# A change to a kernel

A Trainium2 kernel in raw Bass for eight cores. Each change is traced through the code before it is run; then its result is given, and at the end why.

## The inputs

From the reference program:

~~~python
D_MODEL = 1024
BATCH = 1
SEQ = 2048
DEPTH = 1
N_META = 16
GRID_W = 64
D_ATTN = D_MODEL // 2
N_HEADS = 8
N_KV_HEADS = 2
HEAD_DIM = D_ATTN // N_HEADS
KV_GROUP = N_HEADS // N_KV_HEADS
D_KV = N_KV_HEADS * HEAD_DIM
ROPE_AXIS_PAIRS = HEAD_DIM // 4
ROPE_THETA = 10000.0
Q_BLOCK = 128
D_POOL = D_MODEL // 2
POOL_WINDOWS = (2, 4, 8, 16)
N_POOL_GROUPS = len(POOL_WINDOWS)
POOL_GROUP = D_POOL // N_POOL_GROUPS
D_MIX = D_ATTN + D_POOL
D_IN = D_ATTN + 2 * D_KV + D_POOL
D_FF = -(-8 * D_MODEL // (3 * 256)) * 256
EPS = 1e-6
kernel_name = "hybrid_gqa_axialrope_multiscale_pool_swiglu"
_drawn_inputs = setup_inputs
def setup_inputs(seed: int = 0) -> dict:
    key = jax.random.key(seed)
    ks = jax.random.split(key, 14)
    f32 = jnp.float32
    def gain(k, shape):
        return 1.0 + 0.05 * jax.random.normal(k, shape, f32)
    return {
        "x": jax.random.normal(ks[0], (BATCH, SEQ, D_MODEL), f32),
        "meta_tokens": jax.random.normal(ks[1], (N_META, D_MODEL), f32),
        "norm_mix": gain(ks[2], (DEPTH, D_MODEL)),
        "w_in": jax.random.normal(ks[3], (DEPTH, D_MODEL, D_IN), f32) * D_MODEL ** -0.5,
        "q_norm": gain(ks[4], (DEPTH, HEAD_DIM)),
        "k_norm": gain(ks[5], (DEPTH, HEAD_DIM)),
        "attn_out_norm": gain(ks[6], (DEPTH, D_ATTN)),
        "w_pool": jax.random.normal(ks[7], (DEPTH, N_POOL_GROUPS, POOL_GROUP, POOL_GROUP), f32) * POOL_GROUP ** -0.5,
        "pool_scale": gain(ks[8], (DEPTH, D_POOL)),
        "w_out": jax.random.normal(ks[9], (DEPTH, D_MIX, D_MODEL), f32) * D_MIX ** -0.5,
        "norm_ffn": gain(ks[10], (DEPTH, D_MODEL)),
        "w_ffn_in": jax.random.normal(ks[11], (DEPTH, D_MODEL, 2 * D_FF), f32) * D_MODEL ** -0.5,
        "w_ffn_down": jax.random.normal(ks[12], (DEPTH, D_FF, D_MODEL), f32) * D_FF ** -0.5,
        "norm_final": gain(ks[13], (D_MODEL,)),
    }
def setup_inputs(seed=0):
    import zlib
    import numpy as np
    out = dict(_drawn_inputs(seed))
    spreads = {}
    factors = {}
    for name, (base, spread) in spreads.items():
        noise = np.random.default_rng([zlib.crc32(name.encode()), seed]).standard_normal(out[name].shape)
        drawn = base * np.exp(spread * noise) if base else spread * noise
        out[name] = __import__('jax').numpy.asarray(drawn.astype(out[name].dtype))
    for name, factor in factors.items():
        out[name] = (out[name] * factor).astype(out[name].dtype)
    return out
~~~

## The kernel

This version passes the check below. Parts that the changes do not touch are left out, as marked.

~~~python
from contextlib import ExitStack
from functools import partial
import numpy as np
import concourse.bass as bass
import concourse.mybir as mybir
F32 = mybir.dt.float32
F32R = mybir.dt.float32r
ACT = mybir.ActivationFunctionType
ALU = mybir.AluOpType
AX = mybir.AxisListType
CORES = 8
P = 128
D = 1024
SEQ = 2048
META = 16
GRID_W = 64
HEADS, KV, HD = 8, 2, 64
HG = HEADS // KV
DA = HEADS * HD
DKV = KV * HD
DP = 512
GROUPS = 4
# ... lines 23 to 26 left out
L = META + SEQ
KT = D // P
OWN = SEQ // CORES
HALO = max(WINDOWS) // 2
EXT = META + 2 * HALO
XO = OWN + EXT
UW = OWN + 2 * HALO
CT = OWN // P
REST = CORES - 1
NT = SEQ // P
NKT = NT + 1
PAIRS = CORES + 1
# ... lines 39 to 47 left out
    return pe.matmul(out, st_lo, mv_hi, start=False, stop=stop)
class Shared:
    pass
def project(nc, m, a, sem, sb):
    ident, ones, eps, ps = m.ident, m.ones, m.eps, m.ps
# ... lines 53 to 58 stand in the diff
    x_raw = m.w_raw[:].rearrange("p (s h) n -> p s (h n)", s=X_PAIRS).rearrange("p s (k n) -> p s k n", k=KT)
    wkv_raw = m.q_raw[:].rearrange("p a h n -> p (a h n)")[:, 0:KT * 2 * DKV].rearrange("p (k n) -> p k n", k=KT)
    w_hi = [m.k_st[:, i // 2, SEQ // 2 + i % 2 * DA:SEQ // 2 + (i % 2 + 1) * DA] for i in range(W_RING)]
    w_lo = [m.v_lo[:, i // 2, 8 * (i % 2):8 * (i % 2) + 8].rearrange("p t n -> p (t n)") for i in range(W_RING)]
    o_room = m.o_sb[:].rearrange("p a n -> p (a n)")
    k_tok = o_room[:, 0:2 * CT * DKV].rearrange("p (s t g n) -> p s t g n", s=2, t=CT, g=KV)
    t2 = o_room[:, 2 * CT * DKV:3 * CT * DKV]
# ... lines 66 to 70 left out
    wkv_hi = sb("wkv_hi", [P, KT, 2 * DKV], F32R)
    wkv_lo = sb("wkv_lo", [P, KT, 2 * DKV], F32R)
    xo_hi = sb("xo_hi", [P, KT, XO], F32R)
    xo_lo = sb("xo_lo", [P, KT, XO], F32R)
    q_rot = sb("q_rot", [P, CT, DA])
    q_other = o_room[:, 0:DA]
# ... lines 77 to 93 stand in the diff
    tok_in = [sem(f"p_tok_in{j}") for j in range(T_RING)]
    w_in = [sem(f"p_w_in{j}") for j in range(W_RAW)]
    u_in = [sem(f"p_u_in{j}") for j in range(2)]
    xo_hi_done, xo_lo_done = sem("p_xo_hi_done"), sem("p_xo_lo_done")
    wkv_hi_done, wkv_lo_done = sem("p_wkv_hi_done"), sem("p_wkv_lo_done")
# ... lines 99 to 106 left out
    q_rotated, v_hi_done = sem("p_q_rotated"), sem("p_v_hi_done")
    q_eps_done = sem("p_q_eps_done")
    q_sq_done, q_ssh_done, q_head_sd, q_turn_done, q_post = (sem("p_q_sq_done"), sem("p_q_ssh_done"), sem("p_q_head_sd"),
                                                             sem("p_q_turn_done"), sem("p_q_post"))
    diag_done, rsb_done, rsb_copied = sem("p_diag_done"), sem("p_rsb_done"), sem("p_rsb_copied")
# ... lines 112 to 122 stand in the diff
        return sum(len(tiles(j)) for j in range(i + 1))
    def width(t):
        return P if t < NT else EXT
    def rows(i):
        return META if i == 1 else P
# ... lines 128 to 130 left out
    def own(t):
        return t < CT or t == NT
# ... lines 133 to 148 left out
        before, after = OWN + META, OWN + META + HALO
        return ((HALO, 0, OWN), (0, before, HALO), (HALO + OWN, after, HALO))
    def wait_u_low(eng, k):
        if k in U_POOL:
            eng.wait_ge(u_pool_lo, U_POOL.index(k) + 1)
        else:
            eng.wait_ge(u_lo_done, k + 1 - sum(c < k for c in U_POOL))
    def sync(sp):
        half = KT // 2
        def load_tokens(n):
            t, r = TILES[n], width(TILES[n])
            if n >= T_RING:
                sp.wait_ge(ss_done, n - T_RING + 1)
            sp.dma_start(x_tok[0:r, n % T_RING, :], a["x_tok"][t * P:t * P + r]).then_inc(tok_in[n % T_RING], 16)
        def load_x(c):
            if c in (2, 3):
                sp.wait_ge(w_lo_done, (c - 1) * W_RAW // 2)
# ... lines 166 to 171 stand in the diff
                sp.dma_start(u_raw[:, k, :], a["w_qu"][KT + k]).then_inc(u_in[h], 16)
        sp.dma_start(g_in[:], a["norm_mix"]).then_inc(g_in_in, 16)
        for i, g in enumerate(("q_norm", "k_norm")):
            sp.dma_start(g_row[:, i * HD:(i + 1) * HD], a[g].unsqueeze(0)).then_inc(g_row_in, 16)
        for i in range(OWN_PARTS):
            sp.dma_start(part(m.x_own, i), part(a["x_own"], i)).then_inc(own_in[i], 16)
            for w in range(PART * i, PART * (i + 1)):
# ... lines 179 to 200 stand in the diff
            act.wait_ge(own_in[i], 16)
            split_hi(act, part(xo_hi, i), part(m.x_own, i)).then_inc(xo_hi_done, 1)
        def split_w(w):
            act.wait_ge(w_in[w], 16)
            if w >= W_RING:
                act.wait_ge(w_used, w - W_RING + 1)
            split_hi(act, w_hi[w % W_RING], w_raw[:, w, :], g_in[:, w:w + 1]).then_inc(w_hi_done, 1)
        def split_u(k):
            act.wait_ge(u_in[2 * k // KT], 16 * KT // 2)
            act.wait_ge(kv_done, NKT - CT if k < KT // 2 else NKT)
            if k in U_POOL:
                act.wait_ge(u_gained, U_POOL.index(k) + 1)
                split_hi(act, u_place(m.rounded, k), u_raw[:, k, :]).then_inc(u_hi_done, 1)
            else:
                split_hi(act, u_place(m.rounded, k), u_raw[:, k, :], g_in[:, k:k + 1]).then_inc(u_hi_done, 1)
# ... lines 216 to 224 left out
        def square(n):
            r, x = width(TILES[n]), x_tok[:, n % T_RING, :]
            act.wait_ge(tok_in[n % T_RING], 16 * (n // T_RING + 1))
            act.activation(x[0:r], x[0:r], ACT.Square, accum_out=ss[0:r, n:n + 1]).then_inc(ss_done, 1)
        def deviations(i):
            n0, n1, r = tiles_until(i) - len(tiles(i)), tiles_until(i), width(tiles(i)[0])
            act.wait_ge(ss_done, n1)
            act.activation(sd[0:r, n0:n1], ss[0:r, n0:n1], ACT.Sqrt, scale=1.0 / D, bias=eps[0:r]).then_inc(sd_done, 1)
        def key_square(i):
            n, r = len(tiles(i)), rows(i)
            act.wait_ge(kv_done, tiles_until(i))
            if i:
                act.wait_ge(ssh_done, i)
            n0 = tiles_until(i) - n
            both = ps[0:r, i % KV_RING, :].rearrange("p (t s g n) -> p t s g n", t=CT, s=2, g=KV)
            if i >= V_ACT:
                act.wait_ge(rs_done, i + 1)
                for j in range(n):
                    act.activation(m.v_hi[0:r, :, tiles(i)[j], 0:HD], both[:, j, 1], ACT.Copy,
                                   scale=rs[0:r, n0 + j:n0 + j + 1]).then_inc(v_hi_done, 1)
            act.wait_ge(sd_done, i + 1)
            act.activation(k_sq[0:r, 0:n, :, HD:], sd[0:r, n0:n0 + n].unsqueeze(2).unsqueeze(3).broadcast_to([r, n, KV, 1]),
                           ACT.Square, scale=(HD * EPS) ** 0.5)
            act.activation(k_sq[0:r, 0:n, :, 0:HD], both[:, 0:n, 0], ACT.Square).then_inc(k_sq_done, 1)
        def head_norm(i):
            n, r = len(tiles(i)), rows(i)
            act.wait_ge(ssh_done, i + 1)
            act.activation(sdh[0:r, 0:n], ssh[0:r, 0:n], ACT.Sqrt, scale=1.0 / HD).then_inc(head_sd, 1)
        def key_hi(i):
            w = keys(i).stop - keys(i).start
            act.wait_ge(kt_done, i + 1)
            split_hi(act, m.k_st[0:HD, :, keys(i)],
                     ps[0:HD, KTURN, :].rearrange("p (g n) -> p g n", g=KV)[:, :, 0:w]).then_inc(k_hi_done, 1)
# ... lines 258 to 260 left out
        def query_eps():
            act.wait_ge(sd_done, 1)
            act.activation(q_sq[:, :, :, HD:], sd[:, 0:CT].unsqueeze(2).unsqueeze(3).broadcast_to([P, CT, HEADS, 1]), ACT.Square,
# ... lines 264 to 279 left out
        split(CT + 1)
        square(0)
        square(1)
        deviations(0)
        query_eps()
# ... lines 285 to 300 stand in the diff
            if i + 1 < PAIRS:
                split(tiles(i + 1)[1])
# ... lines 303 to 333 stand in the diff
            act.copy(m.u_sb[:, :, u0:u0 + n], ps[:, U:U + GROUPS, c0:c0 + n]).then_inc(u_copied, 1)
    def vector(dve, chunk_maximum, tail_maximum):
        steps = [0]
        def link(ins):
            steps[0] += 1
            ins.then_inc(dve_step, 1)
            dve.wait_ge(dve_step, steps[0])
# ... lines 341 to 343 left out
        def split_w(w):
            dve.wait_ge(w_hi_done, w + 1)
            dve.scalar_tensor_tensor(w_lo[w % W_RING], w_raw[:, w, :], g_in[:, w:w + 1], w_hi[w % W_RING].bitcast(F32),
                                     ALU.mult, ALU.subtract).then_inc(w_lo_done, 1)
        def split_u(k):
            dve.wait_ge(u_hi_done, k + 1)
            dve.scalar_tensor_tensor(u_place(x_low, k), u_raw[:, k, :], g_in[:, k:k + 1], u_place(m.rounded, k).bitcast(F32),
                                     ALU.mult, ALU.subtract).then_inc(u_lo_done, 1)
        def split_kv(k):
            dve.wait_ge(wkv_hi_done, k + 1)
            dve.scalar_tensor_tensor(wkv_lo[:, k, :], wkv_raw[:, k, :], g_in[:, k:k + 1], wkv_hi[:, k, :].bitcast(F32),
                                     ALU.mult, ALU.subtract).then_inc(wkv_lo_done, 1)
        def norms(i):
            n0, n1, r = tiles_until(i) - len(tiles(i)), tiles_until(i), width(tiles(i)[0])
            dve.wait_ge(sd_done, i + 1)
# ... lines 359 to 369 stand in the diff
            n, r, t0, n0 = len(tiles(i)), rows(i), tiles(i)[0], tiles_until(i) - len(tiles(i))
            both = ps[0:r, i % KV_RING, :].rearrange("p (t s g n) -> p t s g n", t=CT, s=2, g=KV)
            k, v = both[:, 0:n, 0], both[:, 0:n, 1]
            whole = lambda x: x[0:r, 0:n * DKV].rearrange("p (t g n) -> p t g n", t=n, g=KV)
            dve.wait_ge(rs_done, i + 1)
            dve.wait_ge(k_sq_done, i + 1)
            dve.tensor_reduce(ssh[0:r, 0:n], k_sq[0:r, 0:n], AX.X, ALU.add).then_inc(ssh_done, 1)
            if i < V_ACT:
                for j in range(n):
                    last = dve.tensor_scalar(m.v_hi[0:r, :, t0 + j, 0:HD], v[:, j], rs[0:r, n0 + j:n0 + j + 1], None, ALU.mult)
                link(last)
            else:
                dve.wait_ge(v_hi_done, CT * (i - V_ACT + 1))
            for j in range(n):
                half = lambda x: x.rearrange("p g (b n) -> p g b n", b=2)
                sin = rope[0:r, n0 + j, HD:].rearrange("p (b n) -> p b n", b=2).unsqueeze(1).broadcast_to([r, KV, 2, HD // 2])
                dve.tensor_tensor(half(whole(t2)[:, j]), turned(k[:, j]), sin, ALU.mult)
            for j in range(n):
                last = dve.scalar_tensor_tensor(m.v_lo[0:r, :, t0 + j], v[:, j], rs[0:r, n0 + j:n0 + j + 1],
                                                m.v_hi[0:r, :, t0 + j, 0:HD].bitcast(F32), ALU.mult, ALU.subtract)
            link(last)
            link(dve.tensor_tensor(k, k, rope[0:r, n0:n0 + n, 0:HD].unsqueeze(2).broadcast_to([r, n, KV, HD]), ALU.mult))
            link(dve.tensor_tensor(k, k, whole(t2), ALU.add))
            dve.wait_ge(head_sd, i + 1)
            link(dve.reciprocal(rsh[0:r, 0:n], sdh[0:r, 0:n]))
            if i >= 2:
                dve.wait_ge(kt_done, i - 1)
            dve.tensor_tensor(k_tok[0:r, i % 2, 0:n], k, rsh[0:r, 0:n].unsqueeze(3).broadcast_to([r, n, KV, HD]),
                              ALU.mult).then_inc(k_post, 1)
        def key_lo(i):
            w = keys(i).stop - keys(i).start
            dve.wait_ge(k_hi_done, i + 1)
            dve.tensor_tensor(m.k_st[HD:P, :, keys(i)], ps[0:HD, KTURN, :].rearrange("p (g n) -> p g n", g=KV)[:, :, 0:w],
                              m.k_st[0:HD, :, keys(i)].bitcast(F32), ALU.subtract).then_inc(k_lo_done, 1)
        def query_rotate(j):
            q = ps[:, Q + j, :].rearrange("p (h n) -> p h n", n=HD)
            whole = lambda x: x.rearrange("p (h n) -> p h n", n=HD)
            half = lambda x: whole(x).rearrange("p h (b n) -> p h b n", b=2)
            dve.wait_ge(q_sq_done, j + 1)
            sin = rope_q[:, j, HD:].rearrange("p (b n) -> p b n", b=2).unsqueeze(1).broadcast_to([P, HEADS, 2, HD // 2])
            link(dve.tensor_tensor(half(q_other), turned(q), sin, ALU.mult))
            link(dve.tensor_tensor(q, q, rope_q[:, j, 0:HD].unsqueeze(1).broadcast_to([P, HEADS, HD]), ALU.mult))
            link(dve.tensor_tensor(whole(q_rot[:, j]), q, whole(q_other), ALU.add))
# ... lines 413 to 415 left out
        def query_reciprocal(j):
            dve.wait_ge(q_head_sd, j + 1)
            dve.reciprocal(rsq[:, j], sdq[:, j]).then_inc(q_turn_done, 1)
# ... lines 419 to 422 left out
        for i in range(OWN_PARTS):
            split_own(i)
            for w in range(PART * i, PART * (i + 1)):
                split_w(w)
# ... lines 427 to 436 stand in the diff
        key_post(0)
        norms(1)
# ... lines 439 to 469 stand in the diff
        def split(t):
# ... lines 471 to 485 stand in the diff
            pool.tensor_scalar(u_raw[:, k, :], u_raw[:, k, :], g_in[:, k:k + 1], None, ALU.mult).then_inc(u_gained, 1)
        def split_u(k):
            pool.wait_ge(u_hi_done, k + 1)
            pool.tensor_tensor(u_place(x_low, k), u_raw[:, k, :], u_place(m.rounded, k).bitcast(F32), ALU.subtract).then_inc(u_pool_lo, 1)
        for t in range(CT, NT):
            split(t)
            if t == CT + 3:
                pool.wait_ge(const_in, 16)
                pool.wait_ge(rs_done, 2)
# ... lines 495 to 508 stand in the diff
        ones_row(0)
        pool.wait_ge(u_used, KT)
        ones_row(1)
        scale_pooling(pool)
    def scale_pooling(pool):
        pool.wait_ge(rsb_copied, 1)
        pool.wait_ge(u_copied, 3)
        for u0, c0, n in u_segments():
            pool.tensor_tensor(m.u_sb[:, :, u0:u0 + n], m.u_sb[:, :, u0:u0 + n],
                               rs_b[:, c0:c0 + n].unsqueeze(1).broadcast_to([P, GROUPS, n]), ALU.mult).then_inc(u_scaled, 1)
        pool.wait_ge(u_scaled, 3)
    def tensor(pe, turn_q, score_tail, first_chunk):
# ... lines 521 to 529 left out
        def pool_input(k):
            wait_u_low(pe, k)
            hi, lo = u_place(m.rounded, k), u_place(x_low, k)
            for f in range(GROUPS):
                c = slice(f * P, (f + 1) * P)
                last = matmul3(pe, ps[:, U + f, 0:XO], hi[:, c], lo[:, c], xo_hi[:, k, :], xo_lo[:, k, :], k == 0, k == KT - 1)
            last.then_inc(u_used, 1)
        def keys_values(i, j):
# ... lines 538 to 543 left out
            for k in range(KT):
                if i == 0 and j == 0:
                    pe.wait_ge(wkv_lo_done, k + 1)
                last = matmul3(pe, ps[0:r, i % KV_RING, j * 2 * DKV:(j + 1) * 2 * DKV], hi[:, k, 0:r], lo[:, k, 0:r],
                               wkv_hi[:, k, :], wkv_lo[:, k, :], k == 0, k == KT - 1)
            last.then_inc(kv_done, 1)
        def turn_keys(i):
# ... lines 551 to 556 left out
            for g in range(KV):
                for j in range(len(tiles(i))):
                    c0 = g * OWN + j * P
                    last = pe.transpose(ps[0:HD, KTURN, c0:c0 + r], k_tok[0:r, i % 2, j, g], ident[0:r, 0:r])
            last.then_inc(kt_done, 1)
        def spread_norms():
            pe.wait_ge(diag_done, 3)
            for t in (0, 1, NT):
                r = width(t)
                last = pe.matmul(ps[:, NORMS, columns(t)], ones[0:r, :], rs_diag[0:r, columns(t)], start=True, stop=True)
# ... lines 567 to 571 left out
        pe.matmul(ps[:, KTURN, 0:2 * HD], ones[0:1, :], g_row, start=True, stop=True).then_inc(g_spread, 1)
        for k in range(KT):
            queries(k)
        for i in range(PAIRS):
            for j in range(len(tiles(i))):
                keys_values(i, j)
            if i == PAIRS - 2:
                pe.wait_ge(k_lo_done, 5)
                first_chunk(0)
                first_chunk(1)
            if i >= 2:
                turn_keys(i - 2)
# ... lines 584 to 590 stand in the diff
                score_tail()
        pe.wait_ge(m.chunk_max, 2)
        for k in range(3):
# ... lines 594 to 609 stand in the diff
def encode(nc, m, a):
    W = HG * P
    ROW = 2 * HD
    HALF = SEQ // 2
    CHUNKS = 2 * HG
# ... lines 615 to 619 left out
    FIRST_BANKS = (4, 6, 0, 2, 0, 2, 0, 2)
    FIRST_MAX, K_ONE_PARTS, K_ONE_AT = 0, (0, 7 * OWN, L), 8
# ... lines 622 to 627 left out
    STEPS = CT * KV
    VALUES, MISC = m.VALUES, 7
    HI = 4
    OUT_PAIRS = KT // 2
    POOL_OUT = (0, 1)
    TILE_AT = {t: w for w, t in enumerate(stream_order())}
# ... lines 634 to 637 left out
    ATTENTION, POOLING = 0, 1
    POOL_CUTS = (3, 4)
    LAST = GROUPS // 2
    with ExitStack() as ctx:
        sem = lambda n: ctx.enter_context(nc.semaphore(n))
        ident, ps, q_raw, eps, ones = m.ident, m.ps, m.q_raw, m.eps, m.ones
# ... lines 644 to 647 left out
        with ExitStack() as attention:
            sb = lambda n, s, d=F32: attention.enter_context(nc.sbuf_tensor(n, s, d))
            k_one = sb("k_one", [HD + 1, KV, L], F32R)
# ... lines 651 to 653 left out
            q_lo = sb("q_lo", [HD + 1, KV, W], F32R)
# ... lines 655 to 715 left out
        def rows(kt):
            return P if kt < NT else META
        def on_pool(n):
            return n % 2 == 0 and n >= POOL_FROM if n < NKT else n % NKT in POOL_AT
# ... lines 720 to 727 left out
        def low(subtract, eng, s, kt):
            n, r = NKT * s + kt, rows(kt)
# ... lines 730 to 745 left out
        def _(sp):
            def load_w(w):
                if w < 2 * OUT_PAIRS:
                    half = POOLING if w < OUT_PAIRS else ATTENTION
                    src = a["w_stream"][pair(w % OUT_PAIRS), :, half * DP:(half + 1) * DP].rearrange("d p n -> p d n")
# ... lines 751 to 753 left out
                sp.dma_start(dst, src).then_inc(m.w_in[w % RAW], 16)
            first_sync(sp)
            for dst, src in ((m.g_mix, "mix_norm"), (m.g_ffn, "norm_ffn"), (m.g_final, "norm_final")):
                sp.dma_start(dst[:], a[src]).then_inc(m.gains_in, 16)
            sp.wait_ge(m.k_post, PAIRS)
            sp.wait_ge(m.u_used, KT)
            sp.dma_start(corr[:], a["corr"]).then_inc(const_in, 16)
            sp.dma_start(wp_raw[:], a["w_pool"].rearrange("g p n -> p g n")).then_inc(const_in, 16)
            sp.wait_ge(m.x_lo_done, NT - CT)
            for k in (KT - 2, KT - 1):
                m.wait_u_low(sp, k)
            for w in range(RAW):
                load_w(w)
            for w in range(RAW, W_TILES):
                wait_cut(sp, w - RAW)
                load_w(w)
            by_dve = [k for k in range(KT) if k not in POOL_OUT]
            for i, k in enumerate(by_dve):
# ... lines 772 to 774 left out
                sp.wait_ge(y_out_done, i + 1)
                sp.dma_start(a["out"][:, first:k + 1, :], y_out[:, first:k + 1, :]).then_inc(out_store, 16)
            for i, k in enumerate(POOL_OUT):
                sp.wait_ge(y_out_pool, i + 1)
                sp.dma_start(a["out"][:, k:k + 1, :], y_out[:, k:k + 1, :]).then_inc(out_store, 16)
            sp.wait_ge(out_store, 16 * (len(by_dve) // 2 + len(by_dve) % 2 + len(POOL_OUT)))
        @block.gpsimd
        def _(pool):
# ... lines 783 to 787 left out
            for s in range(STEPS):
                for kt in range(NKT):
                    if on_pool(NKT * s + kt):
# ... lines 791 to 793 left out
                    if s == STEPS - 1 and kt in Y_SQ_AT:
                        i = Y_SQ_AT.index(kt)
                        if i == 0:
                            pool.wait_ge(y_copied, 1)
                            pool.tensor_tensor(sq_y[:], y_sb[:], y_sb[:], ALU.mult).then_inc(sq_y_done, 1)
# ... lines 799 to 816 left out
            for f in range(FT):
                pool.wait_ge(silu_done, f + 1)
                pool.tensor_tensor(silu[:, f % 2, :], silu[:, f % 2, :], rs2[:], ALU.mult).then_inc(scaled_done, 1)
            pool.wait_ge(out_scaled, len(POOL_OUT))
            pool.wait_ge(rsb3_copied, 1)
            for k in POOL_OUT:
                pool.tensor_tensor(y_out[:, k, :], y_out[:, k, :], rs3_b[:], ALU.mult).then_inc(y_out_pool, 1)
        @block.tensor
        def _(pe):
# ... lines 826 to 831 left out
            def score_chunk(x, g, c):
                h, half = c // 2, c % 2
# ... lines 834 to 849 left out
            def first_chunk(c):
                h, half, bank = c % HG, c // HG, FIRST_BANKS[c]
                if c == 0:
                    pe.wait_ge(q_hi_done, 1)
                if c == 1:
                    pe.wait_ge(tail_max, 1)
                if bank in FIRST_BANKS[:c]:
                    pe.wait_ge(chunk_max, max(i for i in range(c) if FIRST_BANKS[i] == bank) + 1)
                for b in range(2):
                    k0 = HALF * half + 512 * b
                    last = pe.matmul(ps[:, bank + b, :], q_hi[:, 0, h * P:(h + 1) * P], m.k_st[:, 0, k0:k0 + 512], start=True, stop=True)
                last.then_inc(chunk_done, 1)
# ... lines 862 to 866 left out
            def score(s, g, kt):
# ... lines 868 to 874 left out
                if kt >= 2 or s > 0:
                    pe.wait_ge(exp_done, NKT * s + kt - 1)
# ... lines 877 to 879 left out
            def values(s, g, kt):
                r = rows(kt)
                wait_low(pe, NKT * s + kt)
                if kt == 0 and s > 0:
                    pe.wait_ge(oT_done, s)
                if kt == 0 and s == 0:
                    pe.wait_ge(m.k_post, PAIRS)
# ... lines 887 to 889 left out
                pe.matmul(ps[:, VALUES, :], m.v_hi[0:r, g, kt, :], lo, start=False, stop=kt == NKT - 1).then_inc(valued, 1)
# ... lines 891 to 1012 left out
        def _(act):
# ... lines 1014 to 1029 left out
            def output(s):
                act.wait_ge(valued, NKT * (s + 1))
# ... lines 1032 to 1077 left out
            def k_one_copy(i):
                c = slice(K_ONE_PARTS[i], K_ONE_PARTS[i + 1])
                act.wait_ge(m.k_hi_done, PAIRS - 1 + i)
# ... lines 1081 to 1134 left out
        def _(dve):
            def chunk_maximum(x, g, c):
                h, half = c // 2, c % 2
                dve.wait_ge(chunk_done, CHUNKS * x + c + 1)
                dve.tensor_reduce(mx[:, g, h, half:half + 1], ps[:, 2 * half:2 * half + 2, :].rearrange("p b n -> p (b n)"),
                                  AX.X, ALU.max).then_inc(chunk_max, 1)
# ... lines 1141 to 1149 left out
            def maximum(x, g):
# ... lines 1151 to 1154 left out
                dve.tensor_tensor(q_raw[:, x, :, ROW], q_raw[:, x, :, 0], mx_all[:], ALU.subtract).then_inc(neg_max_done, 1)
# ... lines 1156 to 1159 left out
            def normalise(s, j):
# ... lines 1161 to 1168 left out
                for odd in range(2):
                    head = slice((2 * j + odd) * P, (2 * j + odd + 1) * P)
                    last = dve.tensor_tensor(m.o_sb[odd * HD:(odd + 1) * HD, 2 * g + j, qt * P:(qt + 1) * P], oT[0:HD, head],
                                             rden[:, head], ALU.mult)
                last.then_inc(o_done, 1)
            def y_low(k):
                dve.wait_ge(y_hi_done, k + 1)
                dve.scalar_tensor_tensor(m.y_lo[:, k, :], y_sb[:, k, :], g_mix[:, GROUPS + k:GROUPS + k + 1],
                                         m.y_hi[:, k, :].bitcast(F32), ALU.mult, ALU.subtract).then_inc(y_lo_done, 1)
# ... lines 1178 to 1182 left out
            def scale_heads(j):
                by = rs_mix[:, ATTENTION, :].unsqueeze(1).broadcast_to([P, 2, OWN])
                dve.tensor_tensor(o_scaled[:, pair(j), :], m.o_sb[:, pair(j), :], by, ALU.mult).then_inc(o_scaled_done, 1)
            def mix_low(k):
                dve.wait_ge(mix_hi_done, k + 1)
                dve.scalar_tensor_tensor(mix_lo[:, k, :], o_scaled[:, k, :], g_mix[:, k:k + 1], mix_hi[:, k, :].bitcast(F32),
                                         ALU.mult, ALU.subtract).then_inc(mix_lo_done, 1)
# ... lines 1190 to 1194 left out
            def base(b):
                by = rs_mix[:, POOLING, :].unsqueeze(1).broadcast_to([P, 2, OWN])
                dve.wait_ge(w_used, b + 1)
                dve.tensor_tensor(x2[:, pair(b), :], ps[:, b, :].rearrange("p (j n) -> p j n", j=2), by, ALU.mult).then_inc(base_scaled, 1)
            def x2_low(d):
                dve.wait_ge(h_hi_done, d + 1)
                dve.scalar_tensor_tensor(h_lo[:, d, :], x2[:, d, :], g_ffn[:, d:d + 1], h_hi[:, d, :].bitcast(F32),
                                         ALU.mult, ALU.subtract).then_inc(h_lo_done, 1)
            def step(s):
                og, prepare = 1 - s % KV, s + 1 < STEPS
                for kt in range(NKT):
                    if prepare and kt + 1 in CHUNK_AT:
                        chunk_maximum(s + 1, og, CHUNK_AT.index(kt + 1))
# ... lines 1208 to 1213 left out
                    if not on_pool(NKT * s + kt):
# ... lines 1215 to 1262 left out
            for f in range(FT):
                dve.wait_ge(w_used, TILE_AT["gate", f] + 1)
                dve.tensor_tensor(gate[:, f % 2, :], ps[:, f % 2, 0:OWN], rs2[:], ALU.mult).then_inc(gate_done, 1)
# ... lines 1266 to 1270 left out
                dve.tensor_tensor(gu[:, f % 2, :], silu[:, f % 2, :], ps[:, UP + f % 2, 0:OWN], ALU.mult).then_inc(gu_done, 1)
# ... lines 1272 to 1283 left out
            for h in range(CT):
                dve.tensor_scalar(rs3_diag[:, tokens(h)], ident[:], rs3[:, h:h + 1], None, ALU.mult).then_inc(diag3_done, 1)
            dve.wait_ge(rsb3_done, CT)
            for k in range(KT):
                if k not in POOL_OUT:
                    dve.scalar_tensor_tensor(y_out[:, k, :], x2[:, k, :], g_final[:, k:k + 1], ps[:, OUT_NORMS, 0:OWN], ALU.mult,
                                             ALU.mult).then_inc(y_out_done, 1)
def pooling_windows(pool, m, sums, corr, wp_raw, const_in, chain, pooled):
    u = m.u_sb
    n = [0]
    def link(ins):
        n[0] += 1
        ins.then_inc(chain, 1)
        pool.wait_ge(chain, n[0])
    a0, b0 = HALO, HALO + OWN
    def group(g, w):
# ... lines 1300 to 1303 left out
        while have < w:
# ... lines 1305 to 1310 left out
            link(pool.tensor_tensor(dst[:, lo:hi], src[:, lo - before:hi - before], src[:, lo + behind:hi + behind], ALU.add))
            src = dst
        link(pool.tensor_scalar(src[:, a0:b0], src[:, a0:b0], 1.0 / w, 1.0, ALU.mult, ALU.mult))
        link(pool.tensor_tensor(src[:, b0 - HALO:b0], src[:, b0 - HALO:b0], corr[:, g, :], ALU.mult))
        link(pool.tensor_tensor(u[:, g, a0:b0], src[:, a0:b0], u[:, g, a0:b0], ALU.subtract))
    def split_channels():
        link(pool.tensor_copy(m.d_hi, u[:, :, a0:b0]))
        link(pool.tensor_tensor(m.d_lo, u[:, :, a0:b0], m.d_hi.bitcast(F32), ALU.subtract))
    def split_weights():
        link(pool.tensor_copy(m.wp_hi, wp_raw[:]))
        link(pool.tensor_tensor(m.wp_lo, wp_raw[:], m.wp_hi.bitcast(F32), ALU.subtract))
        pool.sem_inc(pooled, 1)
    return (*(partial(group, g, w) for g, w in enumerate(WINDOWS)), split_channels, split_weights)
def stream_order():
    order = [("out", d) for d in range(KT)]
    for f in range(FT + 1):
        if f < FT:
            order += [("gate", f), ("up", f)]
        if f:
            order.append(("down", f - 1))
    return order
def build(nc, a):
    m = Shared()
    with ExitStack() as ctx:
        sb = lambda n, s, d=F32: ctx.enter_context(nc.sbuf_tensor(n, s, d))
        sem = lambda n: ctx.enter_context(nc.semaphore(n))
        m.ident, m.ones, m.eps = sb("ident", [P, P]), sb("ones", [P, P]), sb("eps", [P, 1])
        m.ps = ctx.enter_context(nc.psum_tensor("ps", [P, 8, 512], F32))
# ... lines 1339 to 1343 left out
        m.q_hi = sb("q_hi", [P, KV, HG * P], F32R)
        m.rs_b = sb("rs_b", [P, XO])
        m.mx, m.mx_all = sb("mx", [P, KV, HG, 3]), sb("mx_all", [P, HG])
        m.x_own = sb("x_own", [P, KT, XO])
# ... lines 1348 to 1353 left out
        with ExitStack() as kv:
            kvb = lambda n, s, d=F32: kv.enter_context(nc.sbuf_tensor(n, s, d))
            m.k_st = kvb("k_st", [P, KV, L], F32R)
            m.v_hi = kvb("v_hi", [P, KV, NKT, 2 * HD], F32R)
            m.v_lo = kvb("v_lo", [P, KV, NKT, HD], F32R)
            m.q_raw = kvb("q_raw", [P, CT * KV, HG, 2 * HD + 1])
            with ExitStack() as early:
                m.u_sb = early.enter_context(nc.sbuf_tensor("u_sb", [P, GROUPS, UW], F32))
            m.w_over_u = kvb("w_over_u", [P, GROUPS * UW], F32R)
            encode(nc, m, a)
def rope_table():
    pairs = HD // 4
    f32 = np.float32
    t = np.arange(SEQ)
    row = (t // GRID_W - SEQ // GRID_W // 2).astype(f32)
    col = (t % GRID_W - GRID_W // 2).astype(f32)
    freqs = f32(ROPE_THETA) ** (-np.arange(pairs, dtype=f32) / f32(pairs))
    ang = np.zeros((L, 2, pairs), f32)
# ... lines 1372 to 1384 stand in the diff
    for g, w in enumerate(WINDOWS):
        for i in range(HALO):
            pos = META + (core + 1) * OWN - HALO + i
            corr[:, g, i] = w / (min(pos + w // 2, L) - (pos - w // 2))
    return np.ascontiguousarray(rope.transpose(1, 0, 2)), corr
def kernel(x, meta_tokens, norm_mix, w_in, q_norm, k_norm, attn_out_norm, w_pool, pool_scale, w_out,
# ... lines 1391 to 1394 left out
    columns = lambda g: np.ascontiguousarray(g.reshape(-1, P).T)
    rows = lambda w: np.ascontiguousarray(w.reshape(-1, P, w.shape[1]).transpose(1, 0, 2))
    halves_first = lambda w: np.ascontiguousarray(w.reshape(w.shape[0], -1, 2, 2, HD // 4).transpose(0, 1, 3, 2, 4).reshape(w.shape))
    turned = lambda t: np.ascontiguousarray(t.T.reshape(KT, P, -1).transpose(1, 0, 2))
    out_t = w_out[0].reshape(KT, P, KT, P).transpose(2, 1, 0, 3).reshape(KT, P, D)
    in_t = w_ffn_in[0].reshape(KT, P, 2 * FT, P).transpose(2, 1, 0, 3).reshape(2 * FT, P, D)
    down_t = w_ffn_down[0].reshape(FT, P, D)
    tile_of = {"out": lambda i: out_t[i], "gate": lambda i: in_t[i], "up": lambda i: in_t[FT + i], "down": lambda i: down_t[i]}
    shared = {
        "w_kv": rows(np.concatenate([halves_first(w_in[0][:, DA:DA + DKV]), w_in[0][:, DA + DKV:DA + 2 * DKV]], 1)),
        "w_qu": np.concatenate([halves_first(w_in[0][:, :DA]).reshape(KT, P, DA), w_in[0][:, DA + 2 * DKV:].reshape(KT, P, DP)]),
        "w_stream": np.stack([tile_of[kind](i) for kind, i in stream_order()]),
        "norm_mix": columns(norm_mix[0]), "q_norm": halves_first(q_norm)[0], "k_norm": halves_first(k_norm)[0], "w_pool": w_pool[0],
        "mix_norm": columns(np.concatenate([attn_out_norm[0], pool_scale[0]])),
        "norm_ffn": columns(norm_ffn[0]), "norm_final": columns(norm_final), "ident": np.eye(P, dtype=np.float32),
    }
    xs = x[0].reshape(CORES, OWN, D)
    line = np.concatenate([meta_tokens, x[0], np.zeros((HALO, D), np.float32)])
    in_maps = []
    for core in range(CORES):
        rope, corr = core_tables(core)
        at = META + core * OWN
        own = np.concatenate([xs[core], meta_tokens, line[at - HALO:at], line[at + OWN:at + OWN + HALO]])
        given = dict(shared, x_own=turned(own), rope=rope, corr=corr,
                     x_tok=np.concatenate([xs[(core + i) % CORES] for i in range(CORES)] + [own[OWN:]]),
                     x_rest=np.stack([turned(xs[(core + i) % CORES]) for i in range(1, CORES)]))
        in_maps.append({f"in_{k}": np.ascontiguousarray(v) for k, v in given.items()})
# ... lines 1422 to 1425 left out
    turned_back = [r.results[c]["out_x"].transpose(1, 0, 2).reshape(D, OWN).T for c in range(CORES)]
    return np.ascontiguousarray(np.concatenate(turned_back)).reshape(1, SEQ, D)
~~~

## The check

Each version is built for the chip and then run in the instruction-level simulator with its race detector on. The run must end, and the outputs must be finite and agree with the reference within bounds. A version can fail by a data race, a semaphore race, a deadlock, NaN or inf, wrong values, a read of memory that it has not written, or a refusal by the build. The simulator fills memory that was never written with NaN and refuses most reads of bytes that still belong to an earlier tile.

## Change 1, to the kernel above

~~~diff
--- before.py
+++ after.py
@@ -53,6 +53,7 @@
     X_RING, T_RING, W_RAW, W_RING, X_PAIRS, KV_RING = ROUNDED, 4, 8, 4, 4, 3
     OWN_PARTS, PART = 4, KT // 4
     WARM = 20
+    FIRST = 2
     spare = lambda i, n=1: m.w_raw[:, i:i + n, :].rearrange("p s n -> p (s n)")
     w_raw = spare(0, 4).rearrange("p (s n) -> p s n", s=W_RAW)
     u_raw = spare(2, 4).rearrange("p (s n) -> p s n", s=KT)
@@ -77,17 +78,21 @@
     q_sq = sb("q_sq", [P, CT, HEADS, HD + 1])
     rope = sb("rope", [P, NKT, 2 * HD])
     rope_q = sb("rope_q", [P, CT, 2 * HD])
+    ANGLES = (0, FIRST + 1, NKT - 2, NKT)
+    u_room = m.u_sb[:].rearrange("p g n -> p (g n)")
+    angles = [x.rearrange("p (t n) -> p t n", n=HD) for x in
+              (o_room[:, 3 * CT * DKV:3 * CT * DKV + (FIRST + 1) * HD], u_room[:, XO:XO + (REST * CT - 2) * HD], m.rs_b[:, 0:2 * HD])]
     g_in = sb("g_in", [P, KT])
-    g_qk = sb("g_qk", [P, 2, HD])
+    g_qk, g_turned = sb("g_qk", [P, 2, HD]), sb("g_turned", [P, 2, HD])
     k_sq = sb("k_sq", [P, CT, KV, HD + 1])
     ss, sd, rs = sb("ss", [P, NKT]), sb("sd", [P, NKT]), sb("rs", [P, NKT])
     ssh, sdh, rsh = sb("ssh", [P, CT, KV]), sb("sdh", [P, CT, KV]), sb("rsh", [P, CT, KV])
     ssq, sdq, rsq = sb("ssq", [P, CT, HEADS]), sb("sdq", [P, CT, HEADS]), sb("rsq", [P, CT, HEADS])
-    rs_diag = m.u_sb[:].rearrange("p g n -> p (g n)")[:, 0:XO]
+    rs_diag = u_room[:, 0:XO]
     rs_b = m.rs_b
     g_row = rs_diag[0:1, 0:2 * HD]
     g_in_in, g_row_in, g_spread, const_in = sem("p_g_in_in"), sem("p_g_row_in"), sem("p_g_spread"), sem("p_const_in")
-    rope_in = [sem(f"p_rope_in{j}") for j in range(2)]
+    rope_in = [sem(f"p_rope_in{j}") for j in range(3)]
     own_in = [sem(f"p_own_in{i}") for i in range(OWN_PARTS)]
     wkv_in = [sem(f"p_wkv_in{h}") for h in range(2)]
     x_in = [sem(f"p_x_in{j}") for j in range(X_PAIRS)]
@@ -112,11 +117,10 @@
     dve_step, pool_step = sem("p_dve_step"), sem("p_pool_step")
     KTURN, NORMS, Q, U = 3, 4, 5, 4
     NORMS_AT, TURN_AT, TAIL_AT = 4, 5, 6
-    U_POOL = (0, 1, 3, 5)
+    U_POOL = (0, 1, 2, 4, 5)
     V_ACT = PAIRS - 2
     ORDER = (0, CORES, *range(1, CORES))
     TILES = (0, 1, NT, *range(CT, NT))
-    FIRST = 2
     def tiles(i):
         return (0, 1) if i == 0 else (NT,) if i == 1 else (CT * (i - 1), CT * (i - 1) + 1)
     def tiles_until(i):
@@ -166,6 +170,8 @@
             elif c >= X_PAIRS:
                 sp.wait_ge(x_lo_done, CT * (c - X_PAIRS + 1))
             sp.dma_start(x_raw[:, slot_of(c)], a["x_rest"][c]).then_inc(x_in[slot_of(c)], 16)
+        def load_angles(i):
+            sp.dma_start(angles[i], a["rope"][:, ANGLES[i]:ANGLES[i + 1]]).then_inc(rope_in[i], 16)
         def load_u(h):
             sp.wait_ge(x_lo_done, CT * (4 + h))
             for k in range(half * h, half * (h + 1)):
@@ -179,22 +185,24 @@
                 sp.dma_start(w_raw[:, w, :], a["w_qu"][w]).then_inc(w_in[w], 16)
         for h in range(2):
             sp.dma_start(wkv_raw[:, h * half:(h + 1) * half, :], a["w_kv"][:, h * half:(h + 1) * half, :]).then_inc(wkv_in[h], 16)
-        sp.dma_start(rope[:, 0:FIRST + 1], a["rope"][:, 0:FIRST + 1]).then_inc(rope_in[0], 16)
+        load_angles(0)
         load_x(0)
         for n in range(FIRST + 1):
             load_tokens(n)
         sp.dma_start(ident[:], a["ident"]).then_inc(const_in, 16)
         load_x(1)
-        load_tokens(3)
-        load_tokens(4)
-        sp.dma_start(rope[:, FIRST + 1:], a["rope"][:, FIRST + 1:]).then_inc(rope_in[1], 16)
         for c in range(2, REST):
             load_x(c)
-            load_tokens(2 * c + 1)
-            load_tokens(2 * c + 2)
-        for n in range(2 * REST + 1, NKT):
-            load_tokens(n)
+            load_tokens(2 * c - 1)
+            load_tokens(2 * c)
+            if c == 2:
+                load_angles(1)
+                load_angles(2)
+        load_tokens(2 * REST - 1)
+        load_tokens(2 * REST)
         load_u(0)
+        load_tokens(2 * REST + 1)
+        load_tokens(2 * REST + 2)
         load_u(1)
     def scalar(act, q_high, k_one_copy):
         def split_own(i):
@@ -285,16 +293,12 @@
         key_square(0)
         square(2)
         deviations(1)
+        head_norm(0)
+        key_square(1)
         split(CT + 2)
         split(CT + 3)
-        head_norm(0)
-        key_square(1)
         head_norm(1)
-        square(3)
-        square(4)
-        deviations(2)
         for i in range(3, PAIRS):
-            key_square(i - 1)
             if i + 1 < PAIRS:
                 split(tiles(i + 1)[0])
             key_hi(i - 3)
@@ -303,31 +307,33 @@
             if i == 3:
                 query_norm(0)
                 query_norm(1)
-            if i == PAIRS - 1:
-                split_u(0)
-                split_u(1)
-            square(2 * i - 1)
+            square(2 * i - 3)
+            square(2 * i - 2)
+            deviations(i - 1)
+            key_square(i - 1)
             head_norm(i - 1)
-            if i == PAIRS - 1:
-                split_u(2)
-                split_u(3)
-            square(2 * i)
-            deviations(i)
             if i == NORMS_AT + 1:
                 act.wait_ge(rsb_done, 1)
                 act.copy(rs_b[:], ps[:, NORMS, 0:XO]).then_inc(rsb_copied, 1)
             if i == TURN_AT + 1:
                 q_high()
+        square(NKT - 2)
+        square(NKT - 1)
+        deviations(PAIRS - 1)
+        split_u(0)
+        split_u(1)
         key_square(PAIRS - 1)
         key_hi(PAIRS - 3)
+        split_u(2)
+        split_u(3)
+        head_norm(PAIRS - 1)
         split_u(4)
+        key_hi(PAIRS - 2)
         split_u(5)
-        head_norm(PAIRS - 1)
         split_u(6)
+        key_hi(PAIRS - 1)
         split_u(7)
-        key_hi(PAIRS - 2)
         k_one_copy(0)
-        key_hi(PAIRS - 1)
         k_one_copy(1)
         act.wait_ge(u_used, KT)
         for u0, c0, n in u_segments():
@@ -359,11 +365,11 @@
             dve.reciprocal(rs[0:r, n0:n1], sd[0:r, n0:n1]).then_inc(rs_done, 1)
         def gains(out, table, which):
             n = table.shape[1]
-            g = g_qk[:, which, :]
-            dve.tensor_tensor(out[:, :, 0:HD], table[:, :, 0:HD], g.unsqueeze(1).broadcast_to([P, n, HD]), ALU.mult)
-            halves = lambda x: x.rearrange("p t (b n) -> p t b n", b=2)
-            turned = g.rearrange("p (b n) -> p b n", b=2)[:, ::-1, :].unsqueeze(1).broadcast_to([P, n, 2, HD // 2])
-            link(dve.tensor_tensor(halves(out[:, :, HD:]), halves(table[:, :, HD:]), turned, ALU.mult))
+            for half, g in enumerate((g_qk, g_turned)):
+                last = dve.tensor_tensor(out[:, :, half * HD:(half + 1) * HD].rearrange("p t (b n) -> p t b n", b=2),
+                                         table[:, :, half * HD // 2:(half + 1) * HD // 2].unsqueeze(2).broadcast_to([P, n, 2, HD // 2]),
+                                         g[:, which].rearrange("p (b n) -> p b n", b=2).unsqueeze(1).broadcast_to([P, n, 2, HD // 2]), ALU.mult)
+            link(last)
         def turned(x):
             return x.rearrange("p h (b n) -> p h b n", b=2)[:, :, ::-1, :]
         def key_post(i):
@@ -427,10 +433,13 @@
         for k in range(KT):
             split_kv(k)
         dve.wait_ge(g_spread, 1)
-        link(dve.tensor_copy(g_qk[:], ps[:, KTURN, 0:2 * HD].rearrange("p (i n) -> p i n", i=2)))
+        spread = ps[:, KTURN, 0:2 * HD].rearrange("p (i n) -> p i n", i=2)
+        dve.tensor_copy(g_qk[:], spread)
+        dve.tensor_scalar(g_turned[:, :, 0:HD // 2], spread[:, :, HD // 2:], -1.0, None, ALU.mult)
+        link(dve.tensor_copy(g_turned[:, :, HD // 2:], spread[:, :, 0:HD // 2]))
         dve.wait_ge(rope_in[0], 16)
-        gains(rope_q[:], rope[:, 0:CT], 0)
-        gains(rope[:, 0:FIRST + 1], rope[:, 0:FIRST + 1], 1)
+        gains(rope_q[:], angles[0][:, 0:CT], 0)
+        gains(rope[:, 0:FIRST + 1], angles[0], 1)
         query_rotate(0)
         query_rotate(1)
         norms(0)
@@ -439,31 +448,33 @@
         key_post(1)
         query_sums(0)
         query_sums(1)
-        dve.wait_ge(rope_in[1], 16)
-        gains(rope[:, FIRST + 1:], rope[:, FIRST + 1:], 1)
+        for i in (1, 2):
+            dve.wait_ge(rope_in[i], 16)
+            gains(rope[:, ANGLES[i]:ANGLES[i + 1]], angles[i], 1)
         for i in range(3, PAIRS):
-            norms(i - 1)
-            key_post(i - 1)
             key_lo(i - 3)
             if i == 3:
                 query_reciprocal(0)
                 query_reciprocal(1)
             if i == TAIL_AT + 1:
                 tail_maximum()
-        chunk_maximum(0)
-        chunk_maximum(1)
+            if i == PAIRS - 1:
+                chunk_maximum(0)
+                chunk_maximum(1)
+            norms(i - 1)
+            key_post(i - 1)
+        key_lo(PAIRS - 3)
         norms(PAIRS - 1)
-        split_u(2)
-        key_lo(PAIRS - 3)
+        split_u(3)
         key_post(PAIRS - 1)
         key_lo(PAIRS - 2)
-        split_u(4)
-        key_lo(PAIRS - 1)
         chunk_maximum(2)
         split_u(6)
+        key_lo(PAIRS - 1)
+        chunk_maximum(3)
+        chunk_maximum(4)
         split_u(7)
-        chunk_maximum(3)
-        for c in range(HG, 2 * HG):
+        for c in range(HG + 1, 2 * HG):
             chunk_maximum(c)
     def gpsimd(pool, ones_row):
         steps = [0]
@@ -471,15 +482,14 @@
             pool.wait_ge(x_hi_done, t - CT + 1)
             hi, lo = hi_lo(t)
             pool.tensor_tensor(lo, raw_tile(t), hi.bitcast(F32), ALU.subtract).then_inc(x_lo_done, 1)
-        def query_out(j):
+        def query_out(j, g):
             pool.wait_ge(q_turn_done, j + 1)
-            if j == 0:
+            if j == 0 and g == 0:
                 pool.wait_ge(wkv_lo_done, KT)
-            for g in range(KV):
-                for dup in range(2):
-                    last = pool.tensor_tensor(m.q_raw[:, KV * j + g, :, dup * HD:(dup + 1) * HD],
-                                              q_rot[:, j, g * HG * HD:(g + 1) * HG * HD].rearrange("p (h n) -> p h n", n=HD),
-                                              rsq[:, j, g * HG:(g + 1) * HG].unsqueeze(2).broadcast_to([P, HG, HD]), ALU.mult)
+            for dup in range(2):
+                last = pool.tensor_tensor(m.q_raw[:, KV * j + g, :, dup * HD:(dup + 1) * HD],
+                                          q_rot[:, j, g * HG * HD:(g + 1) * HG * HD].rearrange("p (h n) -> p h n", n=HD),
+                                          rsq[:, j, g * HG:(g + 1) * HG].unsqueeze(2).broadcast_to([P, HG, HD]), ALU.mult)
             last.then_inc(q_post, 1)
         def gain_u(k):
             pool.wait_ge(u_in[2 * k // KT], 16 * KT // 2)
@@ -495,14 +505,12 @@
                 for n, o in enumerate((0, 1, NT)):
                     r = width(o)
                     pool.tensor_scalar(rs_diag[0:r, columns(o)], ident[0:r, 0:r], rs[0:r, n:n + 1], None, ALU.mult).then_inc(diag_done, 1)
-            if t == CT + 5:
-                query_out(0)
-            if t == CT + 7:
-                query_out(1)
-        for h in range(2):
-            for k in U_POOL[2 * h:2 * h + 2]:
+            if CT + 4 <= t < CT + 4 + CT * KV:
+                query_out((t - CT - 4) // KV, t % KV)
+        for slices in ((0, 1), (2,), (4, 5)):
+            for k in slices:
                 gain_u(k)
-            for k in U_POOL[2 * h:2 * h + 2]:
+            for k in slices:
                 split_u(k)
         pool.wait_ge(ss_done, NKT)
         pool.wait_ge(u_pool_lo, len(U_POOL))
@@ -584,7 +592,7 @@
             if i == NORMS_AT:
                 spread_norms()
             if i == TURN_AT:
-                pe.wait_ge(q_post, CT)
+                pe.wait_ge(q_post, CT * KV)
                 turn_q()
             if i == TAIL_AT:
                 pe.wait_ge(k_lo_done, 2)
@@ -594,16 +602,18 @@
             pool_input(k)
         turn_keys(PAIRS - 2)
         pool_input(3)
+        first_chunk(2)
+        pool_input(4)
         turn_keys(PAIRS - 1)
-        pool_input(4)
-        first_chunk(2)
         pool_input(5)
         pe.wait_ge(k_lo_done, PAIRS)
         first_chunk(3)
+        first_chunk(4)
         pool_input(6)
-        for c in range(HG, 2 * HG):
-            first_chunk(c)
+        first_chunk(5)
+        first_chunk(6)
         pool_input(7)
+        first_chunk(7)
     m.k_post, m.kv_done, m.u_used, m.x_lo_done, m.u_copied = k_post, kv_done, u_used, x_lo_done, u_copied
     m.wait_u_low, m.k_hi_done, m.k_lo_done = wait_u_low, k_hi_done, k_lo_done
     m.project = (sync, scalar, vector, gpsimd, tensor)
@@ -1372,13 +1382,12 @@
     ang[:SEQ, 0] = row[:, None] * freqs
     ang[:SEQ, 1] = col[:, None] * freqs
     cos, sin = np.cos(ang), np.sin(ang)
-    table = np.stack([cos, cos, -sin, sin], 1)
-    return table.reshape(L, 2 * HD).astype(f32)
+    return np.concatenate([cos, sin], 1).reshape(L, HD).astype(f32)
 def core_tables(core):
     table = rope_table()
     order = [(core + i) % CORES for i in range(CORES)]
-    rope = np.zeros((NKT, P, 2 * HD), np.float32)
-    rope[:NT] = np.concatenate([table[c * OWN:(c + 1) * OWN] for c in order]).reshape(NT, P, 2 * HD)
+    rope = np.zeros((NKT, P, HD), np.float32)
+    rope[:NT] = np.concatenate([table[c * OWN:(c + 1) * OWN] for c in order]).reshape(NT, P, HD)
     rope[NT, :META] = table[SEQ:]
     rope = np.concatenate([rope[:CT], rope[NT:], rope[CT:NT]])
     corr = np.ones((P, GROUPS, HALO), np.float32)
~~~

### Trace

1. Hunks in order.
   - `FIRST = 2` moves up.
   - New `angles` views: `o_room` columns 768 on, `u_room` from `XO`, `m.rs_b` 0:128. New buffer `g_turned`; `rope_in` grows from 2 to 3 semaphores.
   - `U_POOL` becomes (0, 1, 2, 4, 5).
   - SP: `load_angles`; token and `u` loads reordered.
   - Act: `head_norm(0)` and `key_square(1)` earlier; loop body now `key_hi(i-3)`, squares, `deviations(i-1)`, `key_square(i-1)`, `head_norm(i-1)`; tail reordered.
   - DVE: `gains` uses `g_turned`; loop now has `key_lo(i-3)` before `norms(i-1)` and `key_post(i-1)`; tail reordered.
   - Pool: `query_out(j, g)`; new slice groups. PE: `q_post` wait of `CT * KV`; first chunks reordered.
   - Host: the rope table is halved to `[cos, sin]`.

2. Do the `angles` views fit? `XO` = 256 + 32 = 288 and `UW` = 272. View 0: 768 + 3·64 = 960. `normalise` indexes `m.o_sb` up to row 3 and column 255, so at least 1024 columns exist. View 1: 288 + 12·64 = 1056, within 4·272 = 1088, and clear of `rs_diag` at 0:288. View 2: 128 of the 288 columns of `rs_b`. `ANGLES` = (0, 3, 15, 17), so tile counts 3, 12 and 2 match. `g_turned` adds 512 bytes per partition; the full total cannot be formed because allocations are left out.

3. Can Act overwrite `rs_b` while DVE still reads `angles[2]`? Act copies `rs_b` at i = 5. At i = 3 it runs `head_norm(2)`, which waits `ssh_done` ≥ 3. That increment is in `key_post(2)`, which DVE issues after both `gains` calls and their `link` waits. The copy is therefore ordered after the read. `u_sb` is written by Act only after `u_used`, later still.

4. Are the rotation values the same? The old row was cos, cos, -sin, sin. The new `gains` multiplies cos by `g_qk` in both halves, and sin by `g_turned`, whose first half is -g[32:64] and second half g[0:32]. The products are equal. The PSUM reads of `spread` take one PSUM input each, and the destinations are SBUF. DVE's queue is strict FIFO and the third write is linked before `gains` reads. This closes.

5. `U_POOL` counts: DVE now splits 3, 6 and 7. `wait_u_low` gives 4-3 = 1 for k = 3, 7-5 = 2 for k = 6, 8-5 = 3 for k = 7, matching DVE's order. Pool gains 0, 1, 2, 4, 5 in index order, so `u_gained` 1..5 matches Act's waits. Act `split_u(2)` needs `u_gained` 3, after Pool's `split_u(1)`, which needs `u_hi_done` 2; Act has already issued `split_u(1)`. No cycle there.

6. `q_post`: Pool calls `query_out` at t = 6..9 with (j, g) = (0,0), (0,1), (1,0), (1,1), one increment each, so 4 = `CT * KV`. This closes.

7. SP tokens: 0..2, then c = 2..6 gives 3..12, then 13, 14, `load_u(0)`, 15, 16. All 17 are loaded. Token 13 waits `ss_done` 10 and token 16 waits 13; Act has squared those earlier.

8. Act and DVE in the loop, first trip i = 3. Act: `key_hi(0)`, squares 3 and 4, `deviations(2)`, `key_square(2)`, `head_norm(2)`. DVE: `key_lo(0)` waits `k_hi_done` 1, then `norms(2)`, `key_post(2)`. Act's `key_hi(0)` stands before anything that needs `norms(2)`. Middle trip i = 5 has the same shape. Last trip i = 8: Act `key_hi(5)` precedes `key_square(7)`. Since `V_ACT = PAIRS - 2` = 7, `key_square(7)` also executes `act.wait_ge(rs_done, i + 1)` = 8. DVE passes `key_lo(5)` once `key_hi(5)` is done; its `chunk_maximum` calls need PE's i = 7 work, for which `k_lo_done` 5 was given at DVE trip i = 7. Then `norms(7)` raises `rs_done` to 8. The trip closes.

9. The tails are where the order changes relative to that pattern. Act after the loop: `square(NKT - 2)`, `square(NKT - 1)`, `deviations(PAIRS - 1)`, `split_u(0)`, `split_u(1)`, `key_square(PAIRS - 1)`, `key_hi(PAIRS - 3)`. DVE after the loop: `key_lo(PAIRS - 3)`, `norms(PAIRS - 1)`, `split_u(3)`, `key_post(PAIRS - 1)`. Does `key_lo(6)` depend on something behind it?
   - `key_lo(6)` executes `dve.wait_ge(k_hi_done, i + 1)`, that is 7.
   - The loop's `key_hi(i - 3)` for i = 3..8 covers 0..5, so `k_hi_done` is 6 when the loop ends. The seventh increment is `key_hi(6)`, which Act issues after `key_square(8)`.
   - `key_square(8)`: 8 >= `V_ACT` = 7, so it executes `act.wait_ge(rs_done, 9)`.
   - `rs_done` rises by one in each `norms`. The calls before DVE's `key_lo(6)` are `norms(0)`, `norms(1)` and `norms(2)`..`norms(7)`: eight. The ninth is `norms(8)`, placed after `key_lo(6)`.

10. Could another increment break the cycle? The printed increment of `rs_done` is the reciprocal in `norms`; that of `k_hi_done` is in `key_hi`. `k_one_copy(i)` waits `m.k_hi_done` for `PAIRS - 1 + i` = 8 and 9, consistent with nine increments, one per pair. Could an engine go round its own wait? Each engine runs its own instruction stream, and the waits stand in it in program order. Act therefore sits at `rs_done` ≥ 9 and DVE at `k_hi_done` ≥ 7, each needing an instruction behind the other's wait. In the old tail `norms(PAIRS - 1)` came before `key_lo(PAIRS - 3)`, so Act's wait was met first; the move of `key_lo(PAIRS - 3)` ahead of it closes the cycle.

11. Remaining places, briefly. PE's tail begins at `first_chunk(2)`, which uses bank 0, whose earlier contents belong to pairs with i % 3 = 0. DVE's chunk order 2, 3, 4, 5, 6, 7 matches PE's order. PE's `turn_keys(PAIRS - 2)` and the chunks after it are not reached, because `k_post` 9 and `k_hi_done` 7 never arrive.

12. Weighing: step 9's cycle between Act and DVE holds on every schedule and every core, since it depends only on program order and exact counts. No earlier race, illegal operand or unwritten read was found; the space total and the left-out `split` ring wait remain unseen. The forecast is a deadlock: Act in `key_square(8)` on `rs_done`, DVE in `key_lo(6)` on `k_hi_done`.

Verdict before the run: it deadlocks (chance of passing: 2 in 100).

### Result

The version deadlocked.

~~~text
DeadlockException: Deadlock detected!
simulate(): machine quiescent with 42 timeline(s) still parked — deadlock:
  core 0 I-1167: parked on SemWait { wait: SyncWait { sync_type: semaphore, id: 154, ant_name: Some("p_u_pool_lo"), wait_mode: sem_ge_imm, wait_value: Some(3), wait_reg: None }, receive_overhead_ns: 29 }
  core 0 I-129: parked on SemWait { wait: SyncWait { sync_type: semaphore, id: 167, ant_name: Some("p_k_post"), wait_mode: sem_ge_imm, wait_value: Some(9), wait_reg: None }, receive_overhead_ns: 0 }
  core 0 I-345: parked on SemWait { wait: SyncWait { sync_type: semaphore, id: 152, ant_name: Some("p_u_hi_done"), wait_mode: sem_ge_imm, wait_value: Some(3), wait_reg: None }, receive_overhead_ns: 35 }
~~~

## Trying a fix

Step 9 found it: Act and DVE wait on each other. The printed waits are downstream: `p_u_hi_done` 3 fits Pool's `split_u(2)`, `p_u_pool_lo` 3 PE's `pool_input(2)`, and `p_k_post` 9 needs `key_post(8)`. The excerpt shows three of 42 timelines. A repair can raise `rs_done` to 9 before DVE waits for `key_hi(6)`.

~~~diff
--- before.py
+++ after.py
@@ -464,6 +464,6 @@
             norms(i - 1)
             key_post(i - 1)
+        norms(PAIRS - 1)
         key_lo(PAIRS - 3)
-        norms(PAIRS - 1)
         split_u(3)
         key_post(PAIRS - 1)
~~~

`norms(8)` needs only `sd_done` 9, which Act gives before `key_square(8)`. Act then reaches `key_hi(6)` and `split_u(2)`, so DVE, Pool and PE go on. The later tail closes in printed order: `split_u(3)`, `key_post(8)`, `key_lo(7)`, chunk 2, `split_u(6)`, `key_lo(8)`. No count or buffer changes. What remains is a hidden race or overlap around the new `angles` views, or a left-out wait; passing is likelier than not. Chance of passing: 77 in 100.

The patched version passed the check.

The run confirms that with `norms(PAIRS - 1)` first the check passes, so the views, counts and tails left open bring no fault there; the patched version was not run on a chip. The patch cures the fault: it removes the circular wait and adds no semaphore wait. It gives up one part of the change, `key_lo(PAIRS - 3)` ahead of `norms(PAIRS - 1)`. By the printed code, issuing `key_hi(PAIRS - 3)` ahead of `key_square(PAIRS - 1)` on Act should also break this cycle and would keep DVE's new order. That was not run, and it rests on the left-out waits of `turn_keys`.

## Why change 1 failed

The code decides this case: two engines must not each wait for an increment that stands behind the other's wait in program order. Before the change `norms(PAIRS - 1)` stood ahead of `key_lo(PAIRS - 3)` and protected these lines. A chip would hang too: these are ordinary semaphore waits, and the Trainium skill's page "Debugging Trainium Hangs" lists an unsatisfiable set of semaphore waits as a cause.

The trace in hindsight. Steps 9 and 10 decided it, and their counts hold.

Step 11 is false in "PE's tail begins at `first_chunk(2)`": it begins with the `chunk_max` wait, then `pool_input(0)` to `pool_input(2)`, `turn_keys(PAIRS - 2)` and `pool_input(3)`. "uses bank 0" leaves out bank 1, since `bank + b` covers 0 and 1. "because `k_post` 9 and `k_hi_done` 7 never arrive" is the wrong reason: PE stops earlier, likely in `pool_input(2)`, for want of Pool's `split_u(2)`.

Step 12 leaves the space total and the left-out `split` ring wait open. The patched version, changed only in this order, passed, which settles both for the check.

To carry over. When calls are reordered in the engines' streams, list each engine's waits and increments in program order and check that no two or more engines can wait in a circle, each for an increment placed behind the next one's current wait.
